# A change to a kernel

A Trainium2 kernel in Tile. Each change is traced through the code before it is run; then its result is given, and at the end why.

## The inputs

From the reference program:

~~~python
D_MODEL = 1024
BATCH = 1
SEQ = 2048
DEPTH = 1
CHUNK = 64
A_HEADS = 4
A_HEAD_DIM = 64
A_WIDTH = A_HEADS * A_HEAD_DIM
SGU_BLOCK = 128
B_WIDTH = 256
CONV_WIDTH = 31
C_HEADS = 8
C_HEAD_DIM = 64
C_WIDTH = C_HEADS * C_HEAD_DIM
DECAY_LORA = 64
ICLR_LORA = 64
MIX_WIDTH = A_WIDTH + B_WIDTH + C_WIDTH
PLE_DIM = 256
C_SHIFT_COLS = 3 * C_WIDTH + DECAY_LORA + ICLR_LORA
IN_COLS = 3 * A_WIDTH + 3 * B_WIDTH + C_SHIFT_COLS + C_WIDTH
RMS_EPS = 1e-6
LN_EPS = 1e-5
GN_EPS = 64e-5
DECAY_SCALE = math.exp(-0.5)
kernel_name = "hybrid_sgu_conformer_rwkv7_stream"
_drawn_inputs = setup_inputs
def setup_inputs(seed: int = 0) -> dict:
    key = jax.random.key(seed)
    ks = jax.random.split(key, 40)
    f32 = jnp.float32
    def nrm(k, shape, scale):
        return jax.random.normal(k, shape, f32) * scale
    def gain(k, shape):
        return 1.0 + 0.05 * jax.random.normal(k, shape, f32)
    L = DEPTH
    return {
        'x': nrm(ks[0], (BATCH, SEQ, D_MODEL), 1.0),
        'p': nrm(ks[1], (DEPTH, BATCH, SEQ, PLE_DIM), 1.0),
        'pre_norm_g': gain(ks[2], (L, D_MODEL)),
        'w_in': nrm(ks[3], (L, D_MODEL, IN_COLS), D_MODEL ** -0.5),
        'sgu_ln_g': gain(ks[4], (L, A_WIDTH)),
        'sgu_ln_b': nrm(ks[5], (L, A_WIDTH), 0.01),
        'sgu_w': nrm(ks[6], (L, A_HEADS, SGU_BLOCK, SGU_BLOCK), SGU_BLOCK ** -0.5),
        'sgu_b': 1.0 + nrm(ks[7], (L, A_HEADS, SGU_BLOCK), 0.1),
        'conv_w': nrm(ks[8], (L, CONV_WIDTH, B_WIDTH), CONV_WIDTH ** -0.5),
        'conv_b': nrm(ks[9], (L, B_WIDTH), 0.01),
        'conv_ln_g': gain(ks[10], (L, B_WIDTH)),
        'conv_ln_b': nrm(ks[11], (L, B_WIDTH), 0.01),
        'pw_w': nrm(ks[12], (L, B_WIDTH, B_WIDTH), B_WIDTH ** -0.5),
        'pw_b': nrm(ks[13], (L, B_WIDTH), 0.01),
        'shift_mu': jax.random.uniform(ks[14], (L, C_SHIFT_COLS), f32),
        'w0': nrm(ks[15], (L, C_WIDTH), 0.5),
        'w_up': nrm(ks[16], (L, DECAY_LORA, C_WIDTH), 0.5 * DECAY_LORA ** -0.5),
        'a0': nrm(ks[17], (L, C_WIDTH), 0.5),
        'a_up': nrm(ks[18], (L, ICLR_LORA, C_WIDTH), 0.5 * ICLR_LORA ** -0.5),
        'k_k': 0.85 + nrm(ks[19], (L, C_WIDTH), 0.05),
        'k_a': gain(ks[20], (L, C_WIDTH)),
        'r_k': nrm(ks[21], (L, C_HEADS, C_HEAD_DIM), 0.1),
        'lnx_g': gain(ks[22], (L, C_WIDTH)),
        'lnx_b': nrm(ks[23], (L, C_WIDTH), 0.01),
        'w_out': nrm(ks[24], (L, MIX_WIDTH, D_MODEL), MIX_WIDTH ** -0.5),
        'post_norm_g': gain(ks[25], (L, D_MODEL)),
        'ple_w': nrm(ks[26], (L, PLE_DIM, D_MODEL), PLE_DIM ** -0.5),
        'ple_gate_w': nrm(ks[27], (L, D_MODEL, D_MODEL), D_MODEL ** -0.5),
        'ple_gate_b': nrm(ks[28], (L, D_MODEL), 0.01),
    }
def setup_inputs(seed=0):
    import zlib
    import numpy as np
    out = dict(_drawn_inputs(seed))
    spreads = {}
    factors = {'sgu_ln_g': 4.287,
     'sgu_ln_b': 46.773,
     'conv_b': 8.0,
     'conv_ln_g': 4.609,
     'conv_ln_b': 59.558,
     'pw_b': 40.9,
     'k_k': 64.0,
     'lnx_b': 30.131,
     'ple_gate_b': 43.271,
     'sgu_b': 4.385,
     'w_up': 4.712,
     'k_a': 5.031,
     'lnx_g': 6.005}
    for name, (base, spread) in spreads.items():
        noise = np.random.default_rng([zlib.crc32(name.encode()), seed]).standard_normal(out[name].shape)
        drawn = base * np.exp(spread * noise) if base else spread * noise
        out[name] = __import__('jax').numpy.asarray(drawn.astype(out[name].dtype))
    for name, factor in factors.items():
        out[name] = (out[name] * factor).astype(out[name].dtype)
    return out
~~~

## The kernel

This version passes the check below. Parts that the changes do not touch are left out, as marked.

~~~python
import heapq
import math
from collections import defaultdict, deque
from contextlib import ExitStack
import concourse.bass as bass
import concourse.tile as tile
from concourse import mybir
from concourse.masks import make_identity
from concourse._compat import with_exitstack
F32 = mybir.dt.float32
F32R = mybir.dt.float32r
AF = mybir.ActivationFunctionType
ALU = mybir.AluOpType
AX = mybir.AxisListType
T = 2048
D = 1024
HT = 1024
DECAY = math.exp(-0.5)
RMS_EPS = 1e-6
LN_EPS = 1e-5
GN_EPS = 64e-5
V_PRE, V_MU, V_W0, V_A0, V_KK, V_KA, V_RK, V_LG, V_LB = 0, 8, 21, 25, 29, 33, 37, 41, 45
V_CB, V_CG, V_CBB, V_PB, V_SG, V_CW = 49, 51, 53, 55, 57, 59
V_N = 59 + 62
BUFS = {"L": 11, "mk": 7, "inv": 6, "w": 6, "jk": 1, "pg": 1, "ri": 1, "yc": 2, "yn": 1, "h": 2}
@with_exitstack
def hybrid_kernel(ctx, tc, x, x_t, w_in, vecs, wup, pw_w, sgu_wt, sgu_lnb, sgu_b,
                  w_out, post_g, p_t, ple_w, gate_w, gate_b, out):
    nc = tc.nc
    sb = ctx.enter_context(tc.tile_pool(name="sb", bufs=1))
    psp = ctx.enter_context(tc.tile_pool(name="ps", bufs=1, space=bass.MemoryType.PSUM))
    dr = ctx.enter_context(tc.tile_pool(name="dr", bufs=1, space=bass.MemoryType.DRAM))
    ab_s = dr.tile([4, 128, T], F32, name="ab_s")
    ar_s = dr.tile([32, 128, 4, 128], F32, name="ar_s")
    bk_s = dr.tile([32, 128, 4, 2, 64], F32, name="bk_s")
    v_s = dr.tile([T, 2, 4, 64], F32, name="v_s")
    bo_s = dr.tile([4, 128, T], F32, name="bo_s")
    sg_s = dr.tile([4, 128, T], F32, name="sg_s")
    mx_s = dr.tile([T, D], F32, name="mx_s")
    uid = [0]
    def nm(s):
        uid[0] += 1
        return f"{s}{uid[0]}"
    def new(tag, shape=(128, 1024), dt=F32):
        return sb.tile(list(shape), dt, tag=tag, bufs=BUFS[tag], name=nm(tag))
    def at(v):
        tc.cur_priority = int(v * 1000)
    def run(streams):
        heap = []
        for i, g in enumerate(streams):
            heapq.heappush(heap, (next(g), i, g))
        while heap:
            t, i, g = heapq.heappop(heap)
            at(t)
            try:
                heapq.heappush(heap, (next(g), i, g))
            except StopIteration:
                pass
    def zps():
        return psp.tile([128, 1024], F32, tag="z", bufs=2, name=nm("z"))
    def mps(shape=(128, 512), tag="m"):
        return psp.tile(list(shape), F32, tag=tag, bufs=2, name=nm(tag))
    epsr = sb.tile([128, 3], F32, name="epsr")
    nc.gpsimd.memset(epsr[:, 0:1], RMS_EPS)
    nc.gpsimd.memset(epsr[:, 1:2], LN_EPS)
    nc.gpsimd.memset(epsr[:, 2:3], GN_EPS)
    warm = sb.tile([128, 1], F32, name="warm")
    nc.scalar.activation(warm, epsr[:, 0:1], AF.Sqrt)
    ident = sb.tile([128, 128], F32, name="ident")
    make_identity(nc, ident)
    ones64 = sb.tile([128, 128], F32R, name="ones64")
    onesm = sb.tile([128, 128], F32R, name="onesm")
    mask = sb.tile([128, 128], F32, name="mask")
    nc.gpsimd.memset(mask, 0.0)
    nc.gpsimd.memset(mask[0:64, 0:64], 1.0)
    nc.gpsimd.memset(mask[64:128, 64:128], 1.0)
    nc.vector.tensor_copy(out=ones64, in_=mask)
    nc.gpsimd.memset(mask, 1.0)
    nc.vector.tensor_scalar(out=onesm, in0=mask, scalar1=1.0 / 256.0, scalar2=None, op0=ALU.mult)
    for lo in (0, 64):
        nc.gpsimd.affine_select(out=mask[lo:lo + 64, 0:64], in_=mask[lo:lo + 64, 0:64],
                                compare_op=ALU.is_gt, fill=0.0, base=0,
                                pattern=[[1, 64]], channel_multiplier=-1)
        nc.gpsimd.affine_select(out=mask[lo:lo + 64, 64:128], in_=mask[lo:lo + 64, 64:128],
                                compare_op=ALU.is_ge, fill=0.0, base=0,
                                pattern=[[1, 64]], channel_multiplier=-1)
    rst = new("inv", (128, 16, 65))
    nc.gpsimd.memset(rst, 1.0)
    nc.gpsimd.memset(rst[:, :, 0:1], 0.0)
    unit = sb.tile([128, 60], F32, name="unit")
    nc.gpsimd.memset(unit, 0.0)
    nc.gpsimd.memset(unit[:, 28:32], 1.0)
    for q in range(4):
        u4 = unit[32 * q:32 * q + 32, 28:32]
        nc.gpsimd.affine_select(out=u4, in_=u4, compare_op=ALU.is_ge, fill=0.0, base=0,
                                pattern=[[-8, 4]], channel_multiplier=1)
        nc.gpsimd.affine_select(out=u4, in_=u4, compare_op=ALU.is_ge, fill=0.0, base=7,
                                pattern=[[8, 4]], channel_multiplier=-1)
    tinit = bass.AP(tensor=unit.tensor, offset=unit.offset + 28, ap=[unit.ap[0], [-4, 8], [1, 32]])
    vrow = new("yc", (V_N, 128))
    nc.scalar.dma_start(out=vrow, in_=vecs)
    vps = mps((128, V_N))
    nc.tensor.transpose(vps, vrow, ident[:V_N, :V_N])
    vc = sb.tile([128, V_N], F32, name="vc")
    nc.scalar.copy(vc, vps)
    om = sb.tile([128, 17], F32, name="om")
    nc.vector.tensor_scalar(out=om[:, 0:13], in0=vc[:, V_MU:V_MU + 13], scalar1=-1.0, scalar2=1.0,
                            op0=ALU.mult, op1=ALU.add)
    nc.vector.tensor_scalar(out=om[:, 13:17], in0=vc[:, V_KA:V_KA + 4], scalar1=-1.0, scalar2=1.0,
                            op0=ALU.mult, op1=ALU.add)
    def col(i):
        return vc[:, i:i + 1]
    pw_t = new("jk", (128, 2, 256))
    wup_h = new("ri", (128, 2, 512), F32R)
    wup_l = new("yc", (128, 512), F32R)
    swt = new("yc", (128, 4, 128))
    cmat = new("yn", (128, 2, 128))
    def s_const():
        yield -0.3
        nc.sync.dma_start(out=swt, in_=sgu_wt)
        nc.gpsimd.memset(swt[64:128, :, 0:64], 0.0)
        lnb = new("mk", (128, 256))
        nc.sync.dma_start(out=lnb, in_=sgu_lnb.partition_broadcast(128))
        sbr = new("mk", (1, 512))
        nc.sync.dma_start(out=sbr, in_=sgu_b)
        wup_t = new("mk", (128, 512))
        nc.sync.dma_start(out=wup_t, in_=wup)
        for j in range(2):
            hi = slice(64 * j, 64 * j + 64)
            for lo in (0, 64):
                nc.scalar.copy(wup_h[lo:lo + 64, j], wup_t[hi])
            nc.gpsimd.tensor_tensor(out=wup_l[hi], in0=wup_t[hi], in1=wup_h[hi, j], op=ALU.subtract)
        nc.sync.dma_start(out=pw_t, in_=pw_w.rearrange("(k p) n -> p k n", p=128))
        yield 1.5
        cps = mps((128, 2, 128))
        for hd in range(4):
            ct, lo = hd // 2, 64 * (hd % 2)
            nc.tensor.matmul(cps[lo:lo + 64, ct, :], lhsT=lnb[:, hd * 64:hd * 64 + 64], rhs=swt[:, hd, :],
                             start=True, stop=False)
            nc.tensor.matmul(cps[lo:lo + 64, ct, :], lhsT=mask[0:1, 64:128], rhs=sbr[:, hd * 128:hd * 128 + 128],
                             start=False, stop=True)
        nc.vector.tensor_copy(out=cmat, in_=cps)
    zl = sb.tile([128, 13], F32, name="zl")
    halo = sb.tile([128, 2, 30], F32, name="halo")
    nc.gpsimd.memset(halo, 0.0)
    pc = sb.tile([128, 32, 4], F32, name="pc")
    def rstd(dst, src, scale, eps_col, n):
        nc.scalar.activation(dst, src, AF.Sqrt, scale=scale, bias=epsr[:, eps_col:eps_col + 1])
        nc.vector.reciprocal(dst, dst)
    def norm_h(g):
        xt = []
        if g == 0:
            for i in range(4):
                if i == 1:
                    yield
                xi = new("L")
                nc.sync.dma_start(out=xi, in_=x[i * 128:(i + 1) * 128, :])
                junk = new("mk")
                rs = sb.tile([128, 2], F32, tag="rs1", bufs=2, name=nm("rs"))
                nc.scalar.activation(junk, xi, AF.Square, accum_out=rs[:, 0:1])
                rstd(rs[:, 1:2], rs[:, 0:1], 1.0 / D, 0, 1)
                nc.vector.tensor_scalar(out=xi, in0=xi, scalar1=rs[:, 1:2], scalar2=None, op0=ALU.mult)
                xt.append(xi)
            X[g] = xt
            return
        ssq = sb.tile([128, 4], F32, tag="ssq", bufs=2, name=nm("ssq"))
        for i in range(4):
            xi = new("L")
            nc.sync.dma_start(out=xi, in_=x[(4 * g + i) * 128:(4 * g + i + 1) * 128, :])
            nc.scalar.activation(xi, xi, AF.Square, accum_out=ssq[:, i:i + 1])
        rs = sb.tile([128, 4], F32, tag="rs", bufs=2, name=nm("rs"))
        rstd(rs, ssq, 1.0 / D, 0, 4)
        rb = new("mk", (128, 2, 512))
        rt = rb[:, 0].rearrange("p (i t) -> p i t", t=128)
        nc.vector.tensor_copy(out=rt, in_=rs.unsqueeze(2).to_broadcast([128, 4, 128]))
        tp = mps(tag="c")
        for i in range(4):
            nc.tensor.transpose(tp[:, i * 128:(i + 1) * 128], rt[:, i, :], ident)
        nc.scalar.copy(rb[:, 1], tp)
        for k2 in range(4):
            yield
            xk = new("L", (128, 2, 512))
            nc.sync.dma_start(out=xk, in_=x_t[256 * k2:256 * k2 + 256, g * 512:(g + 1) * 512]
                              .rearrange("(k p) t -> p k t", p=128))
            xt += [xk[:, 0], xk[:, 1]]
        X[g] = (xt, rb[:, 1], nc.vector if g % 2 == 0 else nc.gpsimd)
    def parts(src, eng):
        hl = [new("mk", dt=F32R) for _ in range(2)]
        nc.scalar.copy(hl[0], src)
        eng.tensor_tensor(out=hl[1], in0=src, in1=hl[0], op=ALU.subtract)
        return hl
    def sums(ps, ones, hls, sl):
        n = 0
        for hl in hls:
            for t in hl:
                nc.tensor.matmul(ps, lhsT=ones, rhs=t[:, sl], start=(n == 0), stop=(n == 2 * len(hls) - 1))
                n += 1
    def recip(t):
        for g in range(4):
            nc.vector.reciprocal(t[:, g * 256:(g + 1) * 256], t[:, g * 256:(g + 1) * 256])
    def build_h(xr, t):
        h = new("h", (128, 2, 8, 512), F32R)
        if len(xr) == 4:
            for i, xi in enumerate(xr):
                sl = slice(i * 128, (i + 1) * 128)
                for b in range(2):
                    at(t + 0.1 * i + 0.05 * b)
                    k4 = slice(4 * b, 4 * b + 4)
                    xb = xi.rearrange("p (k t) -> p k t", t=128)[:, k4]
                    tp = mps((128, 4, 128))
                    for k in range(4):
                        nc.tensor.transpose(tp[:, k, :], xb[:, k], ident)
                    nc.vector.tensor_tensor(out=xb, in0=tp, in1=vc[:, V_PRE + 4 * b:V_PRE + 4 * b + 4].unsqueeze(2)
                                            .to_broadcast([128, 4, 128]), op=ALU.mult)
                    nc.scalar.copy(h[:, 0, k4, sl], xb)
                    nc.vector.tensor_tensor(out=h[:, 1, k4, sl], in0=xb, in1=h[:, 0, k4, sl], op=ALU.subtract)
            return h
        xt, rb, eng = xr
        for k in range(8):
            at(t + 0.05 * k)
            eng.tensor_tensor(out=xt[k], in0=xt[k], in1=rb, op=ALU.mult)
            nc.scalar.activation(h[:, 0, k, :], xt[k], AF.Identity, scale=col(V_PRE + k))
            nc.vector.scalar_tensor_tensor(out=h[:, 1, k, :], in0=xt[k], scalar=col(V_PRE + k),
                                           in1=h[:, 0, k, :], op0=ALU.mult, op1=ALU.subtract)
        return h
    def load_w(*cts, tag="w"):
        wrs = [new(tag) for _ in cts]
        for wr, ct in zip(wrs, cts):
            nc.sync.dma_start(out=wr, in_=w_in[ct])
        r = []
        for wr in wrs:
            ws = [new("w", dt=F32R) for _ in range(2)]
            nc.scalar.copy(ws[0], wr)
            nc.gpsimd.tensor_tensor(out=ws[1], in0=wr, in1=ws[0], op=ALU.subtract)
            r.append(ws)
        return r if len(cts) > 1 else r[0]
    def gemm1(z, ws, h, g):
        n = 0
        for k in range(8):
            for a, b in ((0, 0), (0, 1), (1, 0)):
                nc.tensor.matmul(z[:, g * 512:(g + 1) * 512], lhsT=ws[a][:, k * 128:(k + 1) * 128],
                                 rhs=h[:, b, k, :], start=(n == 0), stop=(n == 23))
                n += 1
                yield 0.216
    def gemm(z, ws, h, g):
        for _ in gemm1(z, ws, h, g):
            pass
    def gemm_t(z, ws, h, first):
        def product(i, a, b, k, start, stop):
            nc.tensor.matmul(z[:, i * 256:(i + 1) * 256], lhsT=h[:, b, k, i * 128:(i + 1) * 128],
                             rhs=ws[k // 4][a][:, (k % 4) * 256:(k % 4 + 1) * 256], start=start, stop=stop)
        if first:
            for i in range(4):
                for n, (a, b) in enumerate(((0, 0), (0, 1), (1, 0))):
                    for k in range(8):
                        product(i, a, b, k, n == 0 and k == 0, n == 2 and k == 7)
            return
        for j in range(2):
            for k in range(8):
                for n, (i, a, b) in enumerate((i, a, b) for a, b in ((0, 0), (0, 1), (1, 0)) for i in (j, j + 2)):
                    product(i, a, b, k, k == 0 and n < 2, k == 7 and n > 3)
    def shift(j, half, z, tag="L"):
        o = new(tag)
        nc.scalar.activation(o, z, AF.Identity, scale=om[:, j:j + 1])
        nc.vector.scalar_tensor_tensor(out=o[:, 1:], in0=z[:, :HT - 1], scalar=col(V_MU + j), in1=o[:, 1:],
                                       op0=ALU.mult, op1=ALU.add)
        if half == 1:
            nc.vector.scalar_tensor_tensor(out=o[:, 0:1], in0=zl[:, j:j + 1], scalar=col(V_MU + j),
                                           in1=o[:, 0:1], op0=ALU.mult, op1=ALU.add)
        else:
            nc.scalar.copy(zl[:, j:j + 1], z[:, HT - 1:HT])
        return o
    def ch(t):
        return t.rearrange("p (c s) -> p c s", s=64)
    ORDER = [2, 8, 3, 6, 24, 9, 7, 12, 16, 13, 20, 17, 21, 4, 14, 0, 18, 22, 15, 19, 5, 23, 1, 10, 11, 25, 26, 27, 28]
    NG = len(ORDER)
    NT = 6
    LORD = [2, 3] + [ct for ct in ORDER if ct not in (2, 3)]
    TG = {ct: i for i, ct in enumerate(ORDER)}
    W, Z, H, X = {}, {}, {}, {}
    XO = ((-1, -0.94, -0.92, -0.88, -0.86), (-0.84, -0.83, -0.82, -0.81, -0.8))
    def s_weights():
        for half in range(2):
            for n, ct in enumerate(LORD):
                if half == 0 and n < 3:
                    yield -0.95
                    if n == 0:
                        W[0, 2], W[0, 3] = load_w(2, 3, tag="inv")
                    elif n == 2:
                        yield -0.93
                        W[0, ct] = load_w(ct, tag="inv")
                elif half == 0 or n < NG - NT + 2:
                    yield half * NG + n - 2.5
                    W[half, ct] = load_w(ct, tag="inv" if n == 2 else "w")
    def s_x():
        for half in range(2):
            b0 = half * (NG - 3.5)
            for g in range(2):
                ng = norm_h(2 * half + g)
                for t in XO[g]:
                    yield b0 + t
                    next(ng, None)
    def s_gemm():
        for half in range(2):
            b0 = half * NG
            yield b0 - 0.79
            H[2 * half] = build_h(X[2 * half], b0 - 1)
            H[2 * half + 1] = build_h(X[2 * half + 1], b0 - 0.4)
            n = 0
            while n < (NG if half == 0 else NG - NT):
                two = half == 0 and n == NG - 2
                yield b0 + n
                cts = ORDER[n:n + 2] if two else ORDER[n:n + 1]
                for ct in cts:
                    Z[half, ct] = zps()
                if cts[0] in (2, 3):
                    gemm_t(Z[half, cts[0]], [W[half, 2], W[half, 3]], H[2 * half + cts[0] - 2],
                           half == 0 and cts[0] == 2)
                    n += 1
                    continue
                for g in range(2):
                    at(b0 + n + (g if two else 0))
                    for ct in cts:
                        gemm(Z[half, ct], W[half, ct], H[2 * half + g], g)
                n += len(cts)
    def s_lora(half, st):
        b0 = half * NG
        yield b0 + TG[24] + 0.1
        zz = Z[half, 24]
        at(b0 + TG[24] - 5)
        o = shift(12, half, zz, "mk")
        nc.scalar.activation(o[0:64, :], o[0:64, :], AF.Tanh)
        st["wa"] = []
        for j, tag in enumerate(("pg", "mk")):
            wa = new(tag, dt=F32R)
            hi, lo = slice(64 * j, 64 * j + 64), slice(64 - 64 * j, 128 - 64 * j)
            nc.scalar.copy(wa[hi], o[hi])
            nc.gpsimd.tensor_tensor(out=wa[lo], in0=o[hi], in1=wa[hi], op=ALU.subtract)
            st["wa"].append(wa)
    def s_conv(half, ct, st):
        b0 = half * NG
        yield b0 + TG[8 + ct] + 0.1
        at(b0 + TG[8 + ct] - 5)
        sg = new("mk")
        nc.scalar.activation(sg, Z[half, 8 + ct], AF.Sigmoid)
        yield b0 + TG[6 + ct] + 0.1
        at(b0 + TG[6 + ct] - 5)
        y = new("inv", (128, 1054))
        nc.vector.tensor_copy(out=y[:, 0:30], in_=halo[:, ct, :])
        nc.vector.tensor_tensor(out=y[:, 30:], in0=Z[half, 6 + ct], in1=sg, op=ALU.mult)
        if half == 0:
            nc.vector.tensor_copy(out=halo[:, ct, :], in_=y[:, 1024:1054])
        ac = new("inv")
        st["cv", ct] = ac
        nc.vector.tensor_scalar(out=ac, in0=y[:, 0:HT], scalar1=col(V_CW + ct), scalar2=col(V_CB + ct),
                                op0=ALU.mult, op1=ALU.add)
        for i in range(1, 31):
            yield b0 + TG[6 + ct] + 1 + i * 0.42
            nc.vector.scalar_tensor_tensor(out=ac, in0=y[:, i:i + HT], scalar=col(V_CW + 2 * i + ct), in1=ac,
                                           op0=ALU.mult, op1=ALU.add)
    def s_prep(half, p, st):
        b0 = half * NG
        t0 = half * HT
        yield b0 + TG[12 + p] - 0.6
        wa = st["wa"]
        sw = new("L", (128, 16, 65))
        ic = new("mk")
        nc.gpsimd.memset(sw[:, :, 0:1], 0.0)
        def lora(ps, j):
            sl, hi = slice(g * 512, (g + 1) * 512), slice(64 * j, 64 * j + 64)
            nc.tensor.matmul(ps, lhsT=wup_h[:, j, p * 128:(p + 1) * 128], rhs=wa[j][:, sl], start=True, stop=False)
            nc.tensor.matmul(ps, lhsT=wup_l[hi, p * 128:(p + 1) * 128], rhs=wa[j][hi, sl], start=False, stop=True)
        for g in range(2):
            lp = mps(tag="c")
            lora(lp, 0)
            nc.scalar.activation(sw[:, 8 * g:8 * g + 8, 1:65], lp.rearrange("p (c s) -> p c s", s=64),
                                 AF.Sigmoid, bias=col(V_W0 + p))
            lp = mps(tag="c")
            lora(lp, 1)
            nc.scalar.activation(ic[:, g * 512:(g + 1) * 512], lp, AF.Sigmoid, bias=col(V_A0 + p))
        ep = sw
        nc.vector.tensor_tensor_scan(ep.rearrange("p c s -> p (c s)"), rst.rearrange("p c s -> p (c s)"),
                                     sw.rearrange("p c s -> p (c s)"), 0.0, ALU.mult, ALU.add)
        em = new("L")
        nc.scalar.activation(ch(em), ep[:, :, 1:65], AF.Exp, scale=DECAY)
        nc.scalar.activation(ep, ep, AF.Exp, scale=-DECAY)
        nc.scalar.copy(pc[:, 16 * half:16 * half + 16, p], ep[:, :, 64])
        yield b0 + TG[12 + p] + 0.1
        at(b0 + TG[12 + p] - 5)
        rs_ = shift(p, half, Z[half, 12 + p])
        yield b0 + TG[16 + p] + 0.1
        at(b0 + TG[16 + p] - 5)
        ks_ = shift(4 + p, half, Z[half, 16 + p])
        yield b0 + TG[16 + p] + 0.0
        rn = new("mk")
        nc.scalar.activation(rn, ks_, AF.Square, scale=col(V_KK + p))
        hl = parts(rn, nc.gpsimd)
        for g in range(2):
            sp = mps()
            sums(sp, ones64, [hl], slice(g * 512, (g + 1) * 512))
            nc.vector.tensor_scalar(out=rn[:, g * 512:(g + 1) * 512], in0=sp, scalar1=1e-12, scalar2=None,
                                    op0=ALU.max)
        nc.scalar.activation(rn, rn, AF.Sqrt)
        recip(rn)
        nc.vector.scalar_tensor_tensor(out=rn, in0=ks_, scalar=col(V_KK + p), in1=rn,
                                       op0=ALU.mult, op1=ALU.mult)
        yield b0 + TG[20 + p] + 0.1
        at(b0 + TG[20 + p] - 5)
        vs_ = shift(8 + p, half, Z[half, 20 + p], "L")
# ... lines 410 to 450 left out
    def silu_c(half, p):
        sg = new("pg")
        nc.scalar.activation(sg, Z[half, 25 + p], AF.Silu)
        nc.sync.dma_start(out=sg_s[p, :, half * HT:half * HT + HT], in_=sg)
    def s_silu(half):
        for p in range(4):
            b = half * NG + TG[25 + p]
            yield b + 0.1
            at(b - 5)
            silu_c(half, p)
    def s_sgu(half, st):
        b0 = half * NG
        t0 = half * HT
        vn = [new("mk", (128, 4, 256)) for _ in range(2)]
        mv = sb.tile([128, 8, 2], F32, tag="mv", bufs=2, name=nm("mv"))
        for g in range(2):
# ... lines 467 to 469 left out
            rs2 = sb.tile([128, 4], F32, tag="rs2", bufs=2, name=nm("rs2"))
            for i in range(4):
                bst = sb.tile([128, 6], F32, tag="st", bufs=4, name=nm("st"))
                nc.vector.bn_stats(out=bst, in_=zv[:, i, :])
                nc.vector.bn_aggr(out=mv[:, 4 * g + i, :], in_=bst)
            rstd(rs2, mv[:, 4 * g:4 * g + 4, 1], 1.0, 1, 4)
            for i in range(4):
                nc.vector.tensor_scalar(out=vn[g][:, i, :], in0=zv[:, i, :], scalar1=mv[:, 4 * g + i, 0:1],
                                        scalar2=rs2[:, i:i + 1], op0=ALU.subtract, op1=ALU.mult)
        for ct in range(2):
            yield b0 + TG[4 + ct] + 0.1
            at(b0 + TG[4 + ct] - 5)
            ga = new("mk")
            nc.scalar.activation(ga, Z[half, 4 + ct], AF.Silu)
            yield b0 + TG[ct] + 0.1
            at(b0 + TG[ct] - 5)
            nc.vector.tensor_tensor(out=ga, in0=Z[half, ct], in1=ga, op=ALU.mult)
            yield b0 + TG[ct] + 0.5
            oa = new("mk")
            for g in range(2):
                mp = mps((128, 4, 128))
                for b in range(4):
                    for e in range(2):
                        hd = 2 * ct + e
                        nc.tensor.matmul(mp[64 * e:64 * e + 64, b, :],
                                         lhsT=vn[g][:, b, hd * 64:hd * 64 + 64], rhs=swt[:, hd, :],
                                         start=True, stop=True)
                og = oa.rearrange("p (g b t) -> p g b t", g=2, t=128)[:, g]
                nc.vector.scalar_tensor_tensor(out=og, in0=mp, scalar=col(V_SG + ct),
                                               in1=cmat[:, ct, :].unsqueeze(1).to_broadcast([128, 4, 128]),
                                               op0=ALU.mult, op1=ALU.add)
            nc.vector.tensor_tensor(out=oa, in0=oa, in1=ga, op=ALU.mult)
            nc.sync.dma_start(out=ab_s[ct, :, t0:t0 + HT], in_=oa)
    def s_pw(half, st):
        b0 = half * NG
        t0 = half * HT
        yield b0 + NG - 8.5
        cv = [st["cv", ct] for ct in range(2)]
        hls = [parts(c, nc.vector) for c in cv]
        for g in range(2):
            sl = slice(g * 512, (g + 1) * 512)
            mp = mps()
            sums(mp, onesm, hls, sl)
            for ct in range(2):
                nc.vector.tensor_tensor(out=cv[ct][:, sl], in0=cv[ct][:, sl], in1=mp, op=ALU.subtract)
        yield b0 + NG - 7.6
        hls = []
        for ct in range(2):
            sq = new("mk")
            nc.scalar.activation(sq, cv[ct], AF.Square)
            hls.append(parts(sq, nc.vector))
        rb = new("mk")
        for g in range(2):
            sl = slice(g * 512, (g + 1) * 512)
            vp = mps()
            sums(vp, onesm, hls, sl)
            nc.scalar.activation(rb[:, sl], vp, AF.Sqrt, bias=epsr[:, 1:2])
        yield b0 + NG - 7.0
        recip(rb)
        for ct in range(2):
            nc.vector.tensor_tensor(out=cv[ct], in0=cv[ct], in1=rb, op=ALU.mult)
            nc.scalar.activation(cv[ct], cv[ct], AF.Silu, scale=col(V_CG + ct), bias=col(V_CBB + ct))
        if half == 0:
            for ct in range(2):
                yield b0 + TG[10 + ct] + 0.1
                at(b0 + TG[10 + ct] - 5)
                pw_in(half, ct, st)
                for _ in pw_out(half, ct, st):
                    pass
    def pw_in(half, ct, st):
        st["gb", ct] = gb = new("pg")
        nc.scalar.activation(gb, Z[half, 10 + ct], AF.Silu)
    def pw_out(half, ct, st):
        gb = st["gb", ct]
        for g in range(2):
            sl = slice(g * 512, (g + 1) * 512)
            pp = mps(tag="c")
            for k in range(2):
                nc.tensor.matmul(pp, lhsT=pw_t[:, k, ct * 128:(ct + 1) * 128], rhs=st["cv", k][:, sl],
                                 start=(k == 0), stop=(k == 1))
                yield 0.86
            nc.vector.scalar_tensor_tensor(out=gb[:, sl], in0=pp, scalar=col(V_PB + ct), in1=gb[:, sl],
                                           op0=ALU.add, op1=ALU.mult)
        nc.sync.dma_start(out=ab_s[2 + ct, :, half * HT:half * HT + HT], in_=gb)
    S = []
    S += [s_weights(), s_x(), s_gemm(), s_silu(0), s_const()]
    for half in range(2):
        st = {}
        S += [s_lora(half, st), s_conv(half, 0, st), s_conv(half, 1, st)]
        S += [s_prep(half, p, st) for p in range(4)]
        S += [s_sgu(half, st), s_pw(half, st)]
    def split(dst_hi, dst_lo, src):
        nc.scalar.copy(dst_hi, src)
        nc.vector.tensor_tensor(out=dst_lo, in0=src, in1=dst_hi, op=ALU.subtract)
    run(S)
    P2 = 2 * NG - NT
    wo = []
    def load_wo(k):
        if k % 4 == 0:
            wo.append(new("h", (128, 2, 4, 1024), F32R))
        wr = new("w")
        nc.sync.dma_start(out=wr, in_=w_out[k * 128:(k + 1) * 128, :])
        nc.scalar.copy(wo[-1][:, 0, k % 4, :], wr)
        nc.vector.tensor_tensor(out=wo[-1][:, 1, k % 4, :], in0=wr, in1=wo[-1][:, 0, k % 4, :], op=ALU.subtract)
    def tail():
        cts = ORDER[NG - NT:]
        for n, ct in enumerate(cts[:-2]):
            z = Z[1, ct] = zps()
            for g in range(2):
                yield from gemm1(z, W[1, ct], H[2 + g], g)
            if ct < 12:
                pw_in(1, ct - 10, st)
                yield from pw_out(1, ct - 10, st)
            else:
                silu_c(1, ct - 25)
            if n + 2 < NT:
                W[1, cts[n + 2]] = load_w(cts[n + 2])
        for ct in cts[-2:]:
            Z[1, ct] = zps()
        for g in range(2):
            for ct in cts[-2:]:
                yield from gemm1(Z[1, ct], W[1, ct], H[2 + g], g)
                if g == 1:
                    silu_c(1, ct - 25)
            for k in range(4):
                load_wo(4 * g + k)
        pg.append(new("pg"))
        nc.sync.dma_start(out=pg[0], in_=post_g.partition_broadcast(128))
    fq = deque()
    now = [0]
    forced = defaultdict(list)
    def mix(gens, budget=0.0):
        f = now[0]
        used = owed = 0.0
        for g in gens:
            for c in g:
                used += c
                owed += MIX * c
                if owed > 0.4:
                    for c in pad(owed):
                        used += c
                        owed -= c
        for _ in pad(budget - used):
            pass
    def fill(budget):
        at(P2 + 0.4 * now[0])
        mix(forced.pop(now[0], []), budget)
        now[0] += 1
    def pad(t):
        f = now[0]
        while fq and t > 0 and fq[0][0] <= f:
            try:
                c = next(fq[0][1])
                t -= c
                yield c
            except StopIteration:
                fq.popleft()
    def wait(t):
        yield from pad(t)
    def hot():
        at(P2 + 0.4 * now[0] - 8)
    def load_chunk(u, s, i):
        if i == 0:
            u.update({"ar": [], "bt": [], "bk": [], "mk": []})
        c = 2 * s + i
        arbt = new("L", (128, 2, 4, 128))
        nc.sync.dma_start(out=arbt[:, 0], in_=ar_s[c])
        if i == 0:
            u["bk2"] = new("L", (128, 2, 4, 128))
        bk = u["bk2"][:, i]
        nc.sync.dma_start(out=bk, in_=bk_s[c].rearrange("p q k s -> p q (k s)"))
        u["ar"].append(arbt[:, 0])
        u["bt"].append(arbt[:, 1])
        u["bk"].append(bk)
    def load_v(u, s):
        c = 2 * s
        uv2 = new("L", (128, 2, 2, 256))
        for par in range(2):
            lo = 64 * par
            if c == 0:
                nc.gpsimd.memset(uv2[lo:lo + 64, 0, par, :], 0.0)
            lo = 64 - lo
            for k in range(2):
                nc.sync.dma_start(out=uv2[lo:lo + 64, k, par, :],
                                  in_=v_s[(c + k) * 64:(c + k + 1) * 64, par].rearrange("t q d -> t (q d)"))
        u["uv"] = [uv2[:, 0], uv2[:, 1]]
    def scores(u, i, tag="m"):
        if i == 0:
            u["e"] = new("inv", (128, 4, 8, 32))
        gd = u["e"][:, 0]
        ar, bk, bt = u["ar"][i], u["bk"][i], u["bt"][i]
        mk = new("mk", (128, 2, 4, 128))
        u["mk"].append(mk)
        sp = [mps((128, 4, 128), t) for t in ("m", tag)]
        for par in range(2):
            lo = 64 * par
            for p in range(4):
                nc.tensor.matmul(sp[par][:, p, :], lhsT=bk[lo:lo + 64, p, :], rhs=ar[lo:lo + 64, p, :],
                                 start=True, stop=True)
                yield 0.27
        for par in range(2):
            nc.vector.tensor_tensor(out=mk[:, par], in0=sp[par],
                                    in1=mask.unsqueeze(1).to_broadcast([128, 4, 128]), op=ALU.mult)
        for q in range(4):
            par, s0 = q // 2, 32 * (q % 2)
            nc.scalar.copy(gd[32 * q:32 * q + 32, 4 * i:4 * i + 4, :], mk[32 * q:32 * q + 32, par, :, s0:s0 + 32])
        tp = mps((128, 4, 128))
        for p in range(4):
            nc.tensor.transpose(tp[:, p, :], bk[:, p, :], ident)
            yield 0.22
        nc.scalar.copy(bt, tp)
    def inverse(u, s):
        gd, tmp, td, tn = [u["e"][:, i] for i in range(4)]
        ml = new("inv", (128, 32, 32))
        nc.vector.transpose(out=ml.rearrange("l t s -> l (t s)"),
                            in_=gd.rearrange("p c t -> p t c").unsqueeze(2).to_broadcast([128, 32, 4, 8]))
        tl = gd
        nc.vector.tensor_copy(out=tl, in_=tinit)
        if s % 2 == 0:
            tts[0] = new("inv", (128, 2, 8, 64))
        u["tt"] = tt = tts[0][:, s % 2]
        for q in (1, 3):
            nc.gpsimd.memset(tt[32 * q:32 * q + 32, :, 0:32], 0.0)
        for i in range(2):
            for par in range(2):
                lo = 64 * par
                mk, ar = u["mk"][i], u["ar"][i]
                nc.gpsimd.tensor_copy(out=tt[lo:lo + 32, 4 * i:4 * i + 4, 32:64], in_=mk[lo:lo + 32, par, :, 32:64])
                nc.gpsimd.tensor_copy(out=mk[lo:lo + 64, par, :, 0:64], in_=ar[lo:lo + 64, :, 0:64])
        for m in range(31, 0, -1):
            j0 = m // 4
            nj = 8 - j0
# ... lines 702 to 722 left out
    def below2(u):
        zs, td, tt = u["e"][:, 1], u["e"][:, 2], u["tt"]
        tp = mps((128, 8, 32))
        for cp in range(8):
            for par in range(2):
                lo = 64 * par
                nc.tensor.matmul(tp[lo:lo + 32, cp, :], lhsT=zs[lo + 32:lo + 64, cp, :],
                                 rhs=td[lo + 32:lo + 64, cp, :], start=True, stop=True, tile_position=(lo + 32, lo))
        for par in range(2):
            lo = 64 * par
            nc.scalar.copy(tt[lo:lo + 32, :, 32:64], tp[lo:lo + 32])
        yield 0.6
    def chain(s, u, i, state, yc):
# ... lines 736 to 763 left out
        if c < 31:
# ... lines 765 to 771 left out
            nc.vector.tensor_tensor(out=sv, in0=sp, in1=state.rearrange("p (q d) -> p q d", d=64), op=ALU.add)
            nuv = u["uv"][1] if i == 0 else U[s + 1]["uv"][0]
            for par in range(2):
                hi = slice(64 * par, 64 * par + 64)
# ... lines 776 to 788 left out
        nc.scalar.copy(yc[:, :, 64 * i:64 * i + 64], yp)
        return st2
    F = {}
    def norm1(t, yc):
# ... lines 793 to 798 left out
        gmv = sb.tile([128, 8, 2], F32, tag="mv", bufs=2, name=nm("gmv"))
        for h in range(8):
            st = sb.tile([128, 6], F32, tag="st", bufs=4, name=nm("st"))
            nc.vector.bn_stats(out=st, in_=yv[:, h, :])
            nc.vector.bn_aggr(out=gmv[:, h, :], in_=st)
        grs = sb.tile([128, 8], F32, tag="grs", bufs=2, name=nm("grs"))
# ... lines 805 to 830 left out
    def outgemm(t):
# ... lines 832 to 842 left out
        sq = sb.tile([128, 1], F32, tag="sq1", bufs=2, name=nm("sq"))
# ... lines 844 to 848 left out
    def load_gate(k):
        if k == 10:
            gbb = new("L")
            nc.sync.dma_start(out=gbb, in_=gate_b.partition_broadcast(128))
            gbt.append(gbb)
            return
        if k == 4:
            gw["h"] = new("h", (128, 2, 4, 1024), F32R)
        if 4 <= k < 8:
            hl = [gw["h"][:, j, k - 4, :] for j in range(2)]
        else:
            hl = [new("mk" if k == 8 or k == 9 and j == 0 else "L", dt=F32R) for j in range(2)]
        wr = new("w")
        src = gate_w[k * 128:(k + 1) * 128, :] if k < 8 else ple_w[(k - 8) * 128:(k - 7) * 128, :]
        nc.sync.dma_start(out=wr, in_=src)
        split(hl[0], hl[1], wr)
        gw[k] = hl
    G = {}
    def gate_in(i):
        tsl = slice(i * 128, (i + 1) * 128)
        x2 = new("inv")
        nc.sync.dma_start(out=x2, in_=mx_s[tsl, :])
        xi = new("inv")
        nc.sync.dma_start(out=xi, in_=x[tsl, :])
        nc.vector.tensor_tensor(out=x2, in0=x2, in1=xi, op=ALU.add)
# ... lines 874 to 879 left out
    def gate_tr(i):
        x2, pT, xT = G[i]
        for b in range(2):
            tp = mps((128, 4, 128))
            for k in range(4):
                nc.tensor.transpose(tp[:, k, :], x2[:, (4 * b + k) * 128:(4 * b + k + 1) * 128], ident)
            nc.scalar.copy(xT[0][:, 4 * b:4 * b + 4, :], tp)
            nc.vector.tensor_tensor(out=xT[1][:, 4 * b:4 * b + 4, :], in0=tp,
                                    in1=xT[0][:, 4 * b:4 * b + 4, :], op=ALU.subtract)
    def gate_mm(i):
# ... lines 890 to 892 left out
        gz = zps()
        ot = new("inv")
        blocks = (range(4), range(4, 8)) if i == 0 else (range(8),)
        pps = []
        def pp_mm(nh):
            pp = mps(tag="c")
            pps.append(pp)
            n = 0
            for k in range(2):
                for a, b in ((0, 0), (0, 1), (1, 0)):
                    nc.tensor.matmul(pp, lhsT=pT[:, a, k, :], rhs=gw[8 + k][b][:, nh * 512:(nh + 1) * 512],
                                     start=(n == 0), stop=(n == 5))
                    n += 1
                    yield 0.216
        def tail_out(sl, z, pp):
            nc.vector.tensor_tensor(out=ot[:, sl], in0=z, in1=gbb[:, sl], op=ALU.add)
            nc.scalar.activation(ot[:, sl], ot[:, sl], AF.Sigmoid)
            nc.vector.tensor_tensor(out=ot[:, sl], in0=pp, in1=ot[:, sl], op=ALU.mult)
            nc.vector.tensor_tensor(out=ot[:, sl], in0=ot[:, sl], in1=x2[:, sl], op=ALU.add)
        for ks in blocks:
            last = ks[-1] == 7
            for nh in range(2):
                if ks[0] == 0:
                    yield from pp_mm(nh)
                w = 256 if i == 15 and nh == 1 else 512
                for c0 in range(512 * nh, 512 * nh + 512, w):
                    sl = slice(c0, c0 + w)
                    z = mps()[:, 0:w] if c0 == 768 else gz[:, sl]
                    for k in ks:
                        for n, (a, b) in enumerate(((0, 0), (0, 1), (1, 0))):
# ... lines 923 to 933 left out
    NS = 16
    BUD = 2.1
    MIX = 0.7
    U = [{} for _ in range(NS + 1)]
    tts = [None]
    def call(fn, *a):
        def g():
            fn(*a)
            return
            yield
        return g()
    pg = []
    with tc.manual_schedule(engines={mybir.EngineType.PE}):
# ... lines 947 to 957 left out
        def go(t, *gens):
            at(P2)
            mix(gens, t)
# ... lines 961 to 968 left out
        for s in range(NS):
# ... lines 970 to 996 left out
            forced[f + 2].append(norm2(s))
            fq.append((f + (3 if s >= NS - 3 else 5), outgemm(s)))
            U[s].clear()
        P3 = P2 + 0.4 * now[0]
        gates = [gate_mm(0)]
        def upto(g):
            for c in g:
                if c is None:
                    return
        fill(BUD)
        while fq and fq[0][0] <= now[0] + 3:
# ... lines 1008 to 1016 left out
        for i in range(16):
            at(P3 + 1.4 * i)
            g = gates[0] if i == 0 else gate_mm(i)
            for n, _ in enumerate(g):
                if n == 2 and i < 15:
                    gate_in(i + 1)
                if n == (18 if i == 0 else 36) and i < 15:
                    gate_tr(i + 1)
_TC = dict(schedule_with_timeline_sim=True)
_NAMES = ["x", "x_t", "w_in", "vecs", "wup", "pw_w", "sgu_wt", "sgu_lnb", "sgu_b",
          "w_out", "post_g", "p_t", "ple_w", "gate_w", "gate_b"]
def _layout(i):
    import numpy as np
    def c(a):
        return np.ascontiguousarray(a)
    def rows(a):
        return np.reshape(a, (-1, 128))
    vecs = np.concatenate(
        [rows(i[n]) for n in ("pre_norm_g", "shift_mu", "w0", "a0", "k_k", "k_a", "r_k", "lnx_g", "lnx_b",
                              "conv_b", "conv_ln_g", "conv_ln_b", "pw_b", "sgu_ln_g", "conv_w")], 0)
    w = i["w_in"][0].reshape(8, 128, 29, 128).transpose(2, 1, 0, 3).reshape(29, 128, 1024)
    v = i["w_in"][0][:, 256:512].reshape(2, 4, 128, 256).transpose(0, 2, 1, 3).reshape(2, 128, 1024)
    return {
        "x": c(i["x"][0]),
        "x_t": c(i["x"][0].T),
# ... lines 1042 to 1055 left out
def kernel(**inputs):
# ... lines 1057 to 1062 left out
    for name in _NAMES:
        a = laid[name]
        arrays[f"in_{name}_dram"] = a
        args.append(nc.dram_tensor(f"in_{name}_dram", a.shape, mybir.dt.from_np(a.dtype), kind="ExternalInput").ap())
    args.append(nc.dram_tensor("out_0_dram", (T, D), F32, kind="ExternalOutput").ap())
    with tile.TileContext(nc, **_TC) as tc:
        hybrid_kernel(tc, *args)
    r = _run(nc, [arrays], core_ids=[0])
    return r.results[0]["out_0_dram"].reshape(1, T, D)
~~~

## The check

Each version is built for the chip and then run in the instruction-level simulator with its race detector on. The run must end, and the outputs must be finite and agree with the reference within bounds. A version can fail by a data race, a semaphore race, a deadlock, NaN or inf, wrong values, a read of memory that it has not written, or a refusal by the build. The simulator fills memory that was never written with NaN and refuses most reads of bytes that still belong to an earlier tile. Tile gives a tile its slot at its first write; tiles of one tag take their slots in the order in which the code first writes them, while other ready work may be reordered; a deadlock over slots is found when the kernel is built. The race detector takes semaphore waits and drains, with what follows from them, as order. Queue order serves between TensorE's matmuls and transposes, except in the row-tile case below; on another engine it does not order a compute instruction's write after an earlier compute instruction's read, whatever the distance. It also counts as data races, when nothing orders them, two engines on one PSUM bank and 32-partition quadrant, reads included; two matmuls from different row tiles of one tiling mode into one bank and quadrant; and two Pool instructions in which different Q7 cores both read or both write the same 16 partitions, the cores being counted from each operand's start partition. A wait on an engine's compute instruction covers its earlier compute instructions. Most reads of SBUF or PSUM bytes last written under another tensor's name are refused, padding included.

## Change 1, to the kernel above

~~~diff
--- before.py
+++ after.py
@@ -37,6 +37,7 @@
     bo_s = dr.tile([4, 128, T], F32, name="bo_s")
     sg_s = dr.tile([4, 128, T], F32, name="sg_s")
     mx_s = dr.tile([T, D], F32, name="mx_s")
+    w_s = dr.tile([29, 128, 2, 1024], F32, name="w_s")
     uid = [0]
     def nm(s):
         uid[0] += 1
@@ -228,12 +229,19 @@
         for wr, ct in zip(wrs, cts):
             nc.sync.dma_start(out=wr, in_=w_in[ct])
         r = []
-        for wr in wrs:
+        for wr, ct in zip(wrs, cts):
             ws = [new("w", dt=F32R) for _ in range(2)]
             nc.scalar.copy(ws[0], wr)
             nc.gpsimd.tensor_tensor(out=ws[1], in0=wr, in1=ws[0], op=ALU.subtract)
+            for j in range(2):
+                nc.sync.dma_start(out=w_s[ct, :, j], in_=ws[j].bitcast(F32))
             r.append(ws)
         return r if len(cts) > 1 else r[0]
+    def again(ct):
+        ws = [new("w", dt=F32R) for _ in range(2)]
+        for j in range(2):
+            nc.sync.dma_start(out=ws[j].bitcast(F32), in_=w_s[ct, :, j])
+        return ws
     def gemm1(z, ws, h, g):
         n = 0
         for k in range(8):
@@ -289,9 +297,12 @@
                     elif n == 2:
                         yield -0.93
                         W[0, ct] = load_w(ct, tag="inv")
-                elif half == 0 or n < NG - NT + 2:
-                    yield half * NG + n - 2.5
-                    W[half, ct] = load_w(ct, tag="inv" if n == 2 else "w")
+                elif half == 0:
+                    yield n - 2.5
+                    W[0, ct] = load_w(ct, tag="inv" if n == 2 else "w")
+                elif n < NG - NT + 2:
+                    yield NG + n - 2.5
+                    W[1, ct] = again(ct)
     def s_x():
         for half in range(2):
             b0 = half * (NG - 3.5)
@@ -583,7 +594,7 @@
             else:
                 silu_c(1, ct - 25)
             if n + 2 < NT:
-                W[1, cts[n + 2]] = load_w(cts[n + 2])
+                W[1, cts[n + 2]] = again(cts[n + 2])
         for ct in cts[-2:]:
             Z[1, ct] = zps()
         for g in range(2):
~~~

### Trace

1. The hunks, in order.
 - `w_s = dr.tile([29, 128, 2, 1024], F32)`: a new DRAM tile of 29·128·2·1024·4 bytes, about 30 MB.
 - `load_w`: the loop also carries `ct`, and two sync DMAs store `ws[0]` and `ws[1]`, viewed as F32, to `w_s[ct, :, j]`.
 - `again(ct)`: two tiles of tag "w" are filled by sync DMAs from `w_s[ct, :, j]`.
 - `s_weights`: half 0 keeps `load_w`, while half 1 calls `again` for n < 25. The half-1 use of tag "inv" at n == 2 disappears.
 - `tail`: `again(cts[n + 2])` replaces `load_w`.

2. Is every `w_s[ct]` written before it is read? In half 0, n = 0 gives `load_w(2, 3, tag="inv")`, n = 1 only yields, and n = 2 yields twice and loads ct 8. Trips n = 3 to 28 take the `half == 0` branch, one ct each. `LORD` is 2, 3, then the remaining 27, so all 29 blocks are stored. The last, ct 28, is stored at priority 25.5. The first half-1 read is ct 2 at 26.5. The highest s_weights read is n = 24, ct 11. `tail` reads cts[2..5] = 25, 26, 27, 28. All the stores are traced earlier in program order, because `run(S)` pops by time and s_weights is one generator. No never-written bytes are read.

3. Do the pairs match? With `load_w(2, 3)` the zip binds wrs[0] to ct 2 and wrs[1] to ct 3, and `cts` is a tuple of the same length. The store for j = 0 is the rounded high part and j = 1 the remainder. `again` returns them as [high, low]. `gemm1` uses `ws[a]` with a in {0, 1}, and `gemm_t` gets `[W[half, 2], W[half, 3]]`, indexed `ws[k // 4][a]`. Both halves used `w_in[ct]` before, so the reloaded bytes equal what half 1 would have computed. Indices stay in range: ct ≤ 28 < 29, and each slice is [128, 1024] on both sides.

4. Is the DRAM round trip ordered? The Trainium skill's DMA page says that a DMA reading what an earlier DMA wrote must wait on its completion semaphore, and that one queue is no substitute. `w_s` is a pool tile, so both accesses go through the tracked history. The store of ct 2 is a write of `w_s[2, :, j]` and the load a read of the same region, so a semaphore wait is generated. The store's read of `ws[j]` also follows ScalarE's copy for j = 0 and Pool's subtraction for j = 1, which are tracked on the tile. A view by `.bitcast` names the same tile, so those edges remain.

5. When do the "w" slots free? The tag has 6. In half 0 each single load takes wr, ws0 and ws1. The ws tiles now have one more reader, the store, which depends only on ws itself. It delays the release but closes no cycle. The initial case is ct 2 and 3 with wr in "inv": 4 "w" slots, then ct 8 with wr in "inv": 2 more, total 6. ct 6 then needs wr plus two, i.e. three frees. The ct 8 gemm (ORDER index 1) and its stores free two, and the ct 3 gemm (index 2) frees four more. The gemms of 2, 8 and 3 need only the six already present, so progress holds.

6. Half 1 by hand. ct 27 and ct 28 of half 0 hold four ws slots until the paired gemm ends, their wr slots being free after the split. `again(2)` takes two, leaving none, and `again(3)` waits for that pair. The pair needs nothing from half 1's weights. After it, slots hold 2, 3 and 8: 2+2+2 = 6. The gemm order is 2 (needing both 2 and 3), 8, 3, 6. All three sets fit at once. ct 6 takes ct 8's two slots after index 1, and the next takes those of 2 or 3 after index 2. A middle trip, n = 12, holds at most three blocks, each freed by an earlier gemm.

7. The tail on the same slots. On entry, blocks 10 and 11 hold four. After gemm 10, `again(25)` is written. After gemm 11, 26 comes; after 25, 27; after 26, 28. The last two gemms hold four slots, and `load_wo`'s wr is freed by its copy and subtraction. In the old code each of these steps also needed a wr, so demand drops. PE is scheduled by hand there, but each gemm's weights are written before it in code order with slots free. For "inv", one short allocation vanishes from half 1, removing a requirement and adding none.

8. Are the DMA operands legal? The DMA page ties casts to GpSimd and says a float32r destination always casts. Here both sides are F32: `ws[j].bitcast(F32)` against an F32 `w_s`. No cast arises on the sync queue. The SBUF side steps partitions in dim 0 only. The DRAM side of `w_s[ct, :, j]` has 4 KiB runs at 8 KiB pitch, 128 rows, far below the descriptor limit.

9. Does the F32 view break the F32R matmul operand? `gemm1` reads tiles declared F32R, last written by a DMA as F32. The bytes were rounded when ScalarE and Pool wrote F32R in half 0, and a copy preserves them. Numerically nothing changes. Whether the builder demands a producer declared F32R for such an operand is not shown: the Trainium skill does not say. `ones64` and `onesm` are filled in F32 first and copied to F32R, which hints at such a demand but does not establish it. This remains the main open risk.

10. Is reuse of a slot safe? `again` writes by DMA into slots whose last readers were PE matmuls, or ScalarE and Pool for a wr. Release of the earlier tile depends on all accessors, now including the new stores, so the write waits for them. SBUF demand is unchanged, since no tag or count grows, and DRAM growth is small beside 24 GiB.

11. Weighing. No race, slot cycle, unwritten read or changed value follows from the printed code. The riskiest new access is the load in `again`, which reads `w_s` after an asynchronous store. It is closed by the tracked dependency on the `dr` tile and by the half-0 loop covering all 29 blocks. The residual doubt is a builder refusal over F32 DMA data used as F32R. The forecast is a pass.

Verdict before the run: it passes the check (chance of passing: 69 in 100).

### Result

The version passed the check. It also gave the right result on a Trainium2 chip.

## Why change 1 passed

A near version was refused by the build:

~~~text
ValueError: only gpsimd can initiate dmas that cast (dtypes that differ, or float32r to float32r), but attempted to cast in_=AP(tensor=Tile(name='w20_145', shape=VecI64([128, 1024]), dtype=dt.float32r, base_partition=0, manual_sbuf_range=None, manual_base_name=None, donated_from=None), offset=0, ap=[[1024, 128], [1, 1024]], const_val=None, runtime_checks=(), dep_tracking_offset=None) to out=AP(tensor=Tile(name='w_s_70', shape=VecI64([29, 128, 2, 1024]), dtype=dt.float32r, base_partition=0, manual_sbuf_range=None, manual_base_name=None, donated_from=None), offset=524288, ap=[[2048, 128], [1, 1024]], const_val=None, runtime_checks=(), dep_tracking_offset=None)
[cut]
~~~

From that version to this one:

~~~diff
--- before.py
+++ after.py
@@ -38,5 +38,5 @@
     sg_s = dr.tile([4, 128, T], F32, name="sg_s")
     mx_s = dr.tile([T, D], F32, name="mx_s")
-    w_s = dr.tile([29, 128, 2, 1024], F32R, name="w_s")
+    w_s = dr.tile([29, 128, 2, 1024], F32, name="w_s")
     uid = [0]
     def nm(s):
@@ -235,5 +235,5 @@
             nc.gpsimd.tensor_tensor(out=ws[1], in0=wr, in1=ws[0], op=ALU.subtract)
             for j in range(2):
-                nc.sync.dma_start(out=w_s[ct, :, j], in_=ws[j])
+                nc.sync.dma_start(out=w_s[ct, :, j], in_=ws[j].bitcast(F32))
             r.append(ws)
         return r if len(cts) > 1 else r[0]
@@ -241,5 +241,5 @@
         ws = [new("w", dt=F32R) for _ in range(2)]
         for j in range(2):
-            nc.sync.dma_start(out=ws[j], in_=w_s[ct, :, j])
+            nc.sync.dma_start(out=ws[j].bitcast(F32), in_=w_s[ct, :, j])
         return ws
     def gemm1(z, ws, h, g):
~~~

The easiest break was the dtype seen by the sync DMAs. The `ws` tiles are `F32R`, and the builder lets only gpsimd issue a DMA that casts. Its message counts "float32r to float32r" as a cast; the Trainium skill's DMA page agrees that a float32r destination always casts. The change declares `w_s` as `F32` and writes `in_=ws[j].bitcast(F32)` and `out=ws[j].bitcast(F32)`, so both ends are float32 and the bytes move unchanged.

The near version declared `w_s` as `F32R` and used bare `ws[j]`. Its message names the first store: tile `w20_145` to `w_s_70` at offset 524288, which is 2·128·2·1024, so ct 2, j 0. The bare load in the near `again` has a float32r destination too and would break the same rule; not run alone.

The rest holds by the code. Half 0 stores all 29 blocks before half 1 reads any, and the DRAM tile's tracked write and read give the completion wait that the DMA page requires. The stored high part and remainder are already the F32R results of ScalarE and Pool, so the reload repeats what half 1 would have computed. Tag "w" needs two slots per reload, where the old load took three once its raw tile used that tag.

The trace in hindsight. The forecast was right. Step 8 decided it: F32 on both sides of the sync DMA, so no cast. Step 9 left open whether the builder wants an F32R producer behind a matmul operand; the build accepted F32 bytes written through a bitcast view, and simulator and chip gave right values, so that doubt is settled for this kernel. Steps 4 and 10 rested on Tile tracking the bitcast view and the DRAM tile under the same tensor; the simulator's race detector reported nothing against either. The slot counts of steps 5 to 7 recount to 6 for three blocks, and the build found no deadlock.

To carry over. When a change spills float32r tiles to DRAM and reloads them on a sync queue, check that both ends of every such DMA are seen as float32, since the builder treats even float32r to float32r as a cast that only gpsimd may issue. Then check that every block is stored before its first reload.
